# A change to a kernel

A Trainium2 kernel in Tile. Each change is traced through the code before it is run; then its result is given, and at the end why.

## The inputs

From the reference program:

~~~python
D_MODEL = 1024
BATCH = 1
SEQ = 256
DEPTH = 2
N_A_LAYERS = DEPTH // 2
N_B_LAYERS = DEPTH - N_A_LAYERS
POOL_WINDOWS = (2, 4, 8, 16)
N_POOL_GROUPS = len(POOL_WINDOWS)
POOL_GROUP = D_MODEL // N_POOL_GROUPS
HEAD_DIM = 64
N_HEADS = D_MODEL // HEAD_DIM
MOBA_BLOCK = 256
MOBA_TOPK = 3
Q_BLOCK = 128
NUM_BUCKETS = 32
MAX_DISTANCE = 128
D_FF = -(-8 * D_MODEL // (3 * 256)) * 256
EPS = 1e-6
DEPTH_2 = 1
CTX_LEN = 256
GRID_W = 64
HG_HEADS = 4
HG_DK = 128
HG_DV = 128
HG_KEY_WIDTH = HG_HEADS * HG_DK
HG_WIDTH = HG_HEADS * HG_DV
HG_CHUNK = 16
CM_CHUNK = 128
CM_GROUPS = 4
CM_WIDTH = 512
CM_GROUP_DIM = CM_WIDTH // CM_GROUPS
ROWS_PER_CHUNK = CM_CHUNK // GRID_W
SPLIT_IDX = (HG_KEY_WIDTH, 2 * HG_KEY_WIDTH, 3 * HG_KEY_WIDTH, 3 * HG_KEY_WIDTH + HG_WIDTH,
             3 * HG_KEY_WIDTH + 2 * HG_WIDTH, 3 * HG_KEY_WIDTH + 2 * HG_WIDTH + 2 * CM_WIDTH)
D_IN = 3 * HG_KEY_WIDTH + 2 * HG_WIDTH + 2 * CM_WIDTH + 2 * D_MODEL
N_EXPERTS = 64
TOP_K = 8
def setup_inputs(seed=0):
    out = dict(first_inputs(seed))
    for name, value in second_inputs(seed + 1).items():
        if name != "x":
            out[name + "_2"] = value
    return out
def setup_inputs(seed=0):
    import zlib
    import numpy as np
    out = dict(_drawn_inputs(seed))
    spreads = {}
    factors = {'ctx_2': 4.952,
     'c_ctx_2': 5.013,
     'g_post_ffn_2': 4.032,
     'lb_logits_2': 6.733,
     'g_hgrn_out_2': 2.775,
     'cm_ln_b_2': 5.651}
    for name, (base, spread) in spreads.items():
        noise = np.random.default_rng([zlib.crc32(name.encode()), seed]).standard_normal(out[name].shape)
        drawn = base * np.exp(spread * noise) if base else spread * noise
        out[name] = jnp.asarray(drawn.astype(out[name].dtype))
    for name, factor in factors.items():
        out[name] = (out[name] * factor).astype(out[name].dtype)
    return out
~~~

## The kernel

This version passes the check below. Parts that the changes do not touch are left out, as marked.

~~~python
from contextlib import ExitStack
import numpy as np
import concourse.bass as bass
import concourse.tile as tile
from concourse import mybir
from concourse.bass import ds
F32 = mybir.dt.float32
F32R = mybir.dt.float32r
BF = mybir.dt.bfloat16
I32 = mybir.dt.int32
AF = mybir.ActivationFunctionType
ALU = mybir.AluOpType
AX = mybir.AxisListType
# ... lines 14 to 16 left out
D = 1024
T = 256
NF = 22
TAIL = 2
EPS = 1e-6
BIG = 1.0e30
N_EX = 64
# ... lines 24 to 30 stand in the diff
NUNIT = len(UNITS)
def column_plan():
    count = {k: UNITS.count(k) * ROOM[k][0] for k in "HMS"}
    assert sum(count.values()) == N_EX - NFIX and 2 * UNITS[:NFIX // 2].count("F") == NFIX
    at = {"H": 0, "M": count["H"], "S": count["H"] + count["M"]}
    cols, first = [], []
    for k in UNITS[NFIX // 2:]:
        first.append(len(cols))
        for _ in range(ROOM[k][0]):
            cols.extend((at[k], s) for s in range(0, ROOM[k][1], 64))
            at[k] += 1
    return cols, first, count["H"], count["H"] + count["M"]
# ... lines 43 to 47 left out
def weight_plan():
    plan = []
    def ffn(l):
        for fb in range(NF):
            plan.extend([("gate", l, fb), ("up", l, fb)])
            if 0 <= fb - 1 < NF - TAIL:
                plan.append(("down", l, fb - 1))
            if l == 1 and fb in CTX_AT:
                plan.append(CTX_UNITS[CTX_AT.index(fb)])
        plan.extend(("down", l, f) for f in range(NF - TAIL, NF))
# ... lines 58 to 62 left out
    for n, k in (("ff", 4), ("fb", 4), ("hq", 4), ("hi", 4), ("cv", 4), ("cu", 4), ("hg", 4), ("ga", 8), ("gb", 8)):
        plan.extend((n, b) for b in range(k))
    for b in range(4):
        plan.extend([("wa", b), ("wb", b)])
    plan.extend(("out", b) for b in range(8))
    return plan
PLAN = weight_plan()
# ... lines 70 to 76 stand in the diff
F0_SPLITS = (None, None, 0)
POOL_SPLITS = (0, None, 1)
O_SPLITS = (None, None, 0)
O_TAIL = 2
AH2 = 1
FIRST = (3, 3)
# ... lines 83 to 88 left out
LO_PARTS = "vvvvvvvvvvvvvvvgvgvgvgvgvgvgvgvgvgvgvgvgvgvgvgvgvgvgvvvvvvvv"
# ... lines 90 to 92 left out
class Stream:
# ... lines 94 to 104 left out
    def splits(self, upto):
        nc = self.K.nc
        while self.ns <= min(upto, len(PLAN) - 1):
# ... lines 108 to 113 left out
            eng = self.lo or (nc.vector if late < 0 or LO_PARTS[late] == "v" else nc.gpsimd)
            eng.tensor_tensor(l, t, h, op=ALU.subtract)
            self.split[self.ns] = (h, l)
            self.ns += 1
    def get(self, spec, ahead=None):
        assert PLAN[self.nu] == spec, (PLAN[self.nu], spec)
        self.splits(self.nu + (self.ahead if ahead is None else ahead))
# ... lines 121 to 123 left out
class Kern:
    def __init__(self, tc, A, dbg=None):
        self.tc, self.nc, self.A, self.dbg = tc, tc.nc, A, dbg
    def dump(self, name, ap):
        if self.dbg is not None and name in self.dbg:
            self.nc.sync.dma_start(out=self.A["dbg_" + name], in_=ap)
    def psw(self, shape=(128, 512)):
        return self.ps.tile(list(shape), F32, tag="w", bufs=2, name="pw")
    def pst(self, shape=(128, 512)):
        return self.ps.tile(list(shape), F32, tag="t", bufs=2, name="pt")
    def psa(self, shape=(128, 512)):
        return self.ps.tile(list(shape), F32, tag="acc", bufs=4, name="pa")
    def small(self, shape, tag, bufs, dt=F32):
        return self.per.tile(list(shape), dt, tag=tag, bufs=bufs, name=tag)
    def row(self, src, at, n, queue=None):
# ... lines 139 to 152 left out
    def new_ss(self):
        return [self.small([128, 2], "ss", 8) for _ in range(2)]
    def share(self, ss, n):
        self.nc.vector.tensor_scalar(ss[:, 0:1], ss[:, 0:1], 1.0 / n, EPS, op0=ALU.mult, op1=ALU.add)
    def rstd(self, ss, n, shared=False):
        if not shared:
            self.share(ss, n)
        return self.root(ss[:, 1:2], ss[:, 0:1], n)
    def root(self, v, b, n):
# ... lines 162 to 164 left out
        nc.vector.reciprocal(r, r)
        return r
    def newton_rsqrt(self, v, y, t):
        V, P = self.nc.vector, self.nc.gpsimd
        V.tensor_scalar(t.bitcast(I32), v.bitcast(I32), 1, None, op0=ALU.logical_shift_right)
        V.tensor_scalar(y.bitcast(I32), t.bitcast(I32), -1, 0x5F3759DF, op0=ALU.mult, op1=ALU.add)
        for _ in range(3):
# ... lines 172 to 175 left out
    def scaled(self, src, r, g, h, sh=None, eng=None):
        nc = self.nc
        sl = slice(512 * h, 512 * h + 512)
        hx = self.small([128, 512], "hx", 3)
        nc.vector.scalar_tensor_tensor(hx, src[:, sl], r, g[:, sl], op0=ALU.mult, op1=ALU.mult)
        if sh is not None:
            (eng or nc.vector).tensor_tensor(hx, hx, sh[:, sl], op=ALU.add)
# ... lines 183 to 190 left out
    def t4_parts(self, pt, c, h, dst):
# ... lines 192 to 194 left out
        self.nc.vector.tensor_tensor(lo[o], pt, hi[o], op=ALU.subtract)
    def fm(self, out, w, act, nk=8, off=0):
        wh, wl = w
        ah, al = act
        for p, (a, b) in enumerate(((wh, ah), (wl, ah), (wh, al))):
# ... lines 200 to 203 left out
    def tm(self, out, act, k, c, w, lo, n, first, last):
        wh, wl = w
        ah, al = act
        cs = slice(128 * c, 128 * c + 128)
        for p, (a, b) in enumerate(((ah, wh), (ah, wl), (al, wh))):
            self.nc.tensor.matmul(out, a[:, k, cs], b[:, lo:lo + n], start=(first and p == 0), stop=(last and p == 2))
    def rows_product(self, nm, act, n_units, tail=TAIL):
        acc = [[self.psa() for _ in range(2)] for _ in range(2)]
        head, at, ws = n_units - tail, [0], {}
# ... lines 213 to 229 left out
    def boundary(self, rest, res, sums, root, half, hT, fills, ahead=1):
        self.ws.lo = self.nc.gpsimd
# ... lines 232 to 234 left out
        def parts(c, h):
            self.t4_parts(pt[c, h], c, h, hT)
# ... lines 237 to 268 left out
        self.ws.lo = None
        self.late = [lambda r=r: self.ada_post(*r) for r in late if r is not None]
    def boundary_early(self, rest, res, sums, root, half, hT, fills, splits):
# ... lines 272 to 278 left out
        self.ws.lo = self.nc.gpsimd
# ... lines 280 to 287 left out
        ps, posts = {}, []
        def fill(nb, h):
            if h == 0:
                ps[nb] = self.psa()
            post = self.ada_half(nb, ps[nb], h)
            if h == 1:
                posts.append(lambda: self.ada_post(*post))
# ... lines 295 to 310 left out
        self.ws.lo = None
# ... lines 312 to 329 left out
    def run(self):
        tc, nc, A = self.tc, self.nc, self.A
        with ExitStack() as ctx:
            ctx.enter_context(tc.manual_schedule())
            self.per = per = ctx.enter_context(tc.tile_pool(name="per", bufs=1))
            self.ps = ctx.enter_context(tc.tile_pool(name="ps", bufs=1, space=PSUM))
# ... lines 336 to 347 left out
            with ExitStack() as ws_ctx:
# ... lines 349 to 357 left out
                self.ep = ctx.enter_context(tc.tile_pool(name="ep", bufs=1, side="right", reuse_waits="tile"))
# ... lines 359 to 366 left out
        self.sc = self.small([128, 8, 32], "sc", 1)
# ... lines 368 to 371 left out
    def ada_load(self, nb, tile):
        nc, A = self.nc, self.A
        two = lambda src: bass.AP(tensor=src.tensor, offset=src.offset, ap=[[0, 2], [1, 512]])
        at = 32 * (nb % 2)
# ... lines 376 to 391 left out
        ps = psum()
# ... lines 393 to 401 left out
    def ada_post(self, nb, ps, mo, gt):
# ... lines 403 to 406 left out
        if gt is not None:
            nc.vector.scalar_tensor_tensor(mo, mo, 1.0 if kind in (1, 4) else 0.0, gt, op0=ALU.add, op1=ALU.mult)
        at = {0: 1, 1: 0, 2: 4, 3: 5, 4: 6, 5: 7}[kind]
# ... lines 410 to 413 left out
    def lower_bounds(self, p):
# ... lines 415 to 419 left out
        def work():
# ... lines 421 to 423 left out
            nc.vector.tensor_tensor(l0, l0, m, op=ALU.subtract)
            nc.vector.tensor_tensor(l1, l1, m, op=ALU.subtract)
            nc.scalar.activation(l, l, AF.Exp)
            nc.vector.tensor_tensor(m, l0, l1, op=ALU.add)
            nc.vector.reciprocal(m, m)
# ... lines 429 to 450 left out
    def ada_fills(self, *nbs):
        f = [lambda nb=nb: self.ada(nb, self.psa) for nb in nbs]
        return f[:-1], [], f[-1:], []
    def pool_mixer(self, p):
# ... lines 455 to 458 left out
        ps = self.psa()
        for _ in range(NWARM):
            nc.tensor.matmul(ps[:, 0:256], z[:, 0:128], z[:, 0:256], start=True, stop=True)
        hs = [slice(512 * e, 512 * e + 512) for e in range(2)]
        g = self.small([128, 1024], "grow", 3)
        pm = p.tile([128, 4, 384], F32, tag="bias", name="pm")
        def gains(e):
            src = A["norm_mixer"]
            nc.sync.dma_start(out=g[:, hs[e]], in_=bass.AP(tensor=src.tensor, offset=src.offset + 512 * e, ap=[[0, 128], [1, 512]]))
        for c in range(2):
            for sl in hs:
# ... lines 470 to 475 left out
        sc = self.row(A["pool_scale"], 0, 1024, nc.sync)
# ... lines 477 to 485 left out
        def gained(c, e):
            nc.vector.tensor_tensor(h[:, c, hs[e]], x[:, c, hs[e]], g[:, hs[e]], op=ALU.mult)
        r = []
        for c in range(2):
            self.squares(x[:, c, :], ss[c])
            r.append(self.rstd(ss[c], 1024))
# ... lines 492 to 501 left out
        for i in range(4):
            nc.vector.tensor_tensor(pw[:, i], pw[:, i], sc[:, None, 256 * i:256 * i + 256].to_broadcast([128, 2, 256]), op=ALU.mult)
# ... lines 504 to 506 left out
        for b in range(8):
            ps = self.psw([128, 256])
# ... lines 509 to 512 left out
        nc.scalar.activation(self.sc[:, :, 0:2], self.cc, AF.Silu)
        self.warm(AF.Sqrt)
        def rest(c, nb):
            acc = self.psa()
            for gg in range(2):
                grp = 2 * nb + gg
                for cc in range(2):
                    nc.tensor.matmul(acc[:, 256 * gg:256 * gg + 256], dT[:, 2 * grp + cc, 128 * c:128 * c + 128],
                                     pw[:, grp, cc, :], start=(cc == 0), stop=(cc == 1))
# ... lines 522 to 525 left out
        self.dump("x_pool", self.x)
    def ffn(self, l, inside):
# ... lines 528 to 531 left out
        for fb in range(NF):
            ps = self.psw()
# ... lines 534 to 541 left out
            if fb == 1:
                acc.extend([self.psa() for _ in range(2)] for _ in range(2))
            if 0 <= fb - 1 < NF - TAIL:
# ... lines 545 to 550 left out
        self.ws.lo = self.nc.gpsimd
        ws = [self.ws.get(("down", l, f), NF - f + DOWN_AHEAD[l]) for f in range(NF - TAIL, NF)]
        early = ((0, 0), (0, 1), (1, 0))[:FIRST[l]]
        for c, nb in early:
            for f, w in zip(range(NF - TAIL, NF - 1), ws):
                down(f, c, nb, w)
        def rest(c, nb):
            if (c, nb) not in early:
                for f, w in zip(range(NF - TAIL, NF - 1), ws):
                    down(f, c, nb, w)
            down(NF - 1, c, nb, ws[-1])
            return acc[c][nb]
# ... lines 563 to 571 stand in the diff
        nc.scalar.copy(ah[:, 0, :], a)
        nc.gpsimd.tensor_tensor(al[:, 0, :], a, ah[:, 0, :], op=ALU.subtract)
        return ah, al
    def first_ffn(self, p):
        inside = {fb: [] for fb in range(NF)}
        def ada(nb):
            def go():
# ... lines 579 to 591 left out
        inside[1].append(work)
        inside[2].append(store)
        for i, fb in enumerate((6, 9, 12, 15)):
            inside[fb].append(lambda i=i: load_bias(i))
        slots = [0, 1, 3, 4, 7, 10, 13, 14, 16, 17, 18, 19, 20, 21]
        for nb in range(1, 8):
            a, b = slots[2 * nb - 2:2 * nb]
            inside[a].append(load(nb))
            inside[b].append(lambda nb=nb: half[nb]())
            if nb < 6:
                inside[b + 2].append(ada(nb))
        inside[2].append(self.lbt[0])
        inside[3].append(self.lbt[1])
        inside[19].append(rows)
        inside[20].append(rows2)
# ... lines 607 to 610 left out
        self.dump("x_ffn0", self.x)
    def bias_table(self, p):
        nc, A = self.nc, self.A
        oh = p.tile([32, 384], F32, tag="oh", name="oh")
        rb = p.tile([32, 16], F32, tag="rb", name="rb")
        ng = p.tile([16, 384], F32, tag="ng", name="ng")
        nc.gpsimd.dma_start(out=oh, in_=A["bucket"])
# ... lines 618 to 620 left out
        def work():
            ps = self.pst([16, 384])
            nc.tensor.matmul(ps, rb, oh, start=True, stop=True)
# ... lines 624 to 633 left out
    def attention(self, p):
# ... lines 635 to 639 left out
        hq = tuple(p.tile([128, 8, 256], F32R, tag="hq", bufs=2, name="hq") for _ in range(2))
        hx = {}
        for b in range(8):
            ps = self.psw([128, 256])
# ... lines 644 to 652 left out
        qT = [p.tile([128, 8, 256], F32, tag="qT", bufs=2, name="qT") for _ in range(2)]
        nc.gpsimd.memset(qT[0][64:128], 0.0)
        nc.gpsimd.memset(qT[1][0:64], 0.0)
        acc = [[self.psa() for _ in range(2)] for _ in range(2)]
# ... lines 657 to 664 left out
        self.dump("kT", kT)
        self.dump("v", v)
# ... lines 667 to 669 left out
        def queries(b):
            ps = self.psw([128, 256])
# ... lines 672 to 674 left out
        def scores(hp):
            S[hp] = [self.psa([128, 384]) for _ in range(2)]
# ... lines 677 to 680 left out
        def largest(hp):
# ... lines 682 to 688 left out
            for c, sl, n in halves:
                nc.vector.reduce_max(mx[hp][:, c, :], s[hp][:, :, sl], axis=AX.X)
# ... lines 691 to 696 left out
        def divide(hp):
            t, m = s[hp], sm[hp]
            nc.vector.reciprocal(m, m)
            for c, sl, n in halves:
                nc.vector.tensor_tensor(t[:, :, sl], t[:, :, sl], m[:, c, :, None].to_broadcast([128, 2, n]),
                                        op=ALU.mult)
        def turn(hp):
            pts[hp] = []
            for e in range(2):
                pp = (self.psw, self.pst)[e]([128, 384])
# ... lines 707 to 710 left out
                pts[hp].append(t)
        def values(hp):
# ... lines 713 to 719 left out
            nc.vector.tensor_tensor(oT[1][:, hp, :], po, oT[0][:, hp, :], op=ALU.subtract)
        parts = {"e": exps, "s": scores, "l": largest, "d": divide, "v": values, "t": turn}
        late = {"e": 2, "s": 1, "l": 1, "d": 2, "v": 3, "t": 2}
        step = None
        self.ws.lo = nc.gpsimd
# ... lines 725 to 745 left out
    def second_ffn(self, p):
# ... lines 747 to 807 left out
        for nb, at in ADA_AT:
# ... lines 809 to 828 left out
        def states():
            self.S = self.per.tile([128, 2, 4, 128], F32, tag="acc8", name="S")
            for d in range(2):
                ps = self.psw([128, 4, 128])
                for h in range(4):
                    hs = slice(128 * h, 128 * h + 128)
# ... lines 835 to 880 left out
    def tile8(self, shape, dt=F32):
        return self.ep.tile(list(shape), dt, tag="ex", bufs=NEX, name="ex")
# ... lines 883 to 888 left out
    def mixer(self):
# ... lines 890 to 976 left out
        side = branches()
# ... lines 978 to 1065 left out
    def gelu2(self, z, dst=None):
        nc = self.nc
        t = self.scratch()[:, 0:z.shape[-1]]
        dst = t if dst is None else dst
# ... lines 1070 to 1075 left out
    def hgrn(self, kf, qT, vt, cs):
# ... lines 1077 to 1079 left out
        for _ in range(2):
            t = self.tile8([128, 2, 4, 256])
            nc.gpsimd.memset(t, 0.0)
            kq.append((t[:, 0], t[:, 1]))
        bk = self.tile8([128, 2, 4, 256])
        b, kT = bk[:, 0], bk[:, 1]
        at = self.tile8([128, 2, 4, 256])
# ... lines 1087 to 1092 left out
        for d in range(2):
# ... lines 1094 to 1108 left out
            def near():
                K, Q = pair()
                nc.vector.tensor_tensor(blk(Q, 16), blk(b, 16), blk(b, 16)[:, :, mid:mid + 1].to_broadcast([128, 64, 16]),
                                        op=ALU.subtract)
# ... lines 1113 to 1117 left out
            def level(L):
                v = lambda t: flat(t).rearrange("p (m two l) -> p m two l", two=2, l=L)
                M = 512 // L
                lst = L - 1 if d == 0 else 0
                tot = v(b)[:, :, src, lst:lst + 1].to_broadcast([128, M, L])
                K, Q = pair()
                Ks, Qt = v(K)[:, :, src, :], v(Q)[:, :, tgt, :]
                nc.vector.tensor_tensor(Ks, tot, v(b)[:, :, src, :], op=ALU.subtract)
# ... lines 1126 to 1131 left out
            def prod(KQ, m):
                K, Q = KQ
                for c in range(2):
# ... lines 1135 to 1138 left out
                    nc.vector.copy_predicated(at[:, c, :, sl],
                                              m[:, None, :].to_broadcast([128, 4, 128]).bitcast(I32), ps)
# ... lines 1141 to 1148 left out
            yield
            for i, L in enumerate((16, 32, 64, 128)):
                cur = level(L)
                yield
# ... lines 1153 to 1157 left out
            yield
            across(prev)
            yield
            if po is None:
                po = [self.psa() for _ in range(2)]
            for c in range(2):
                sl = slice(128 * c, 128 * c + 128)
                for h in range(4):
                    hs = slice(128 * h, 128 * h + 128)
                    terms = [(at[:, c, h, sl], vt[:, c, hs]), (e1[:, h, sl], self.S[:, d, h, :])]
                    if c == tgt:
                        terms.append((at[:, src, h, sl], vt[:, src, hs]))
                    for j, (l, r) in enumerate(terms):
                        nc.tensor.matmul(po[c][:, hs], l, r, start=first[c],
                                         stop=(d == 1 and h == 3 and j == len(terms) - 1), skip_group_check=True)
                        first[c] = False
            yield
        return po
    def post(self, ctx, ws_ctx):
        nc, x = self.nc, self.x
        V = nc.vector
# ... lines 1179 to 1181 left out
        yg = self.yg
# ... lines 1183 to 1185 left out
        while step():
            pass
        self.warm(AF.Sqrt)
        self.h2 = h2 = self.per.tile([128, 2, 2, 1024], F32R, tag="h16", name="h2")
# ... lines 1190 to 1192 left out
        self.br, self.tri8 = tmp[:, 0:64], tmp[:, 64:128].rearrange("p (a b) -> p a b", a=8)
        lg = tmp[:, 128:256].rearrange("p (c e) -> p c e", c=2)
        br = self.A["b_router"]
        nc.gpsimd.dma_start(out=self.br, in_=bass.AP(tensor=br.tensor, offset=0, ap=[[0, 128], [1, 64]]))
        nc.gpsimd.dma_start(out=self.tri8, in_=self.A["tri8"])
        self.ei = self.small([64, 4], "ei", 1)
        nc.gpsimd.dma_start(out=self.ei, in_=self.A["eidx"])
        self.at = self.small([128, 128], "lower", 1)
        nc.gpsimd.dma_start(out=self.at, in_=self.A["colat"])
        self.loads(3 + NEX - 4)
        hs = [slice(512 * h, 512 * h + 512) for h in range(2)]
        def gain(c, nb, acc):
            V.tensor_tensor(yg[:, c, hs[nb]], acc, GP1[:, hs[nb]], op=ALU.mult)
        def sums(c, h, r):
            sl = hs[h]
            V.scalar_tensor_tensor(x[:, c, sl], yg[:, c, sl], r, x[:, c, sl], op0=ALU.mult, op1=ALU.add)
        def gains(c, h, eng):
            sl = hs[h]
            eng.tensor_tensor(yg[:, c, sl], x[:, c, sl], G2[:, sl], op=ALU.mult)
        def resid(c, h, r, eng):
            sums(c, h, r)
            gains(c, h, eng)
        def sqx(c, h):
            self.square(x[:, c, hs[h]], sx[c][:, h:h + 1])
# ... lines 1217 to 1226 stand in the diff
                pts[c, h] = self.pst([128, 4, 128])
                for k in range(4):
                    nc.tensor.transpose(pts[c, h][:, k, :], yg[:, c, 512 * h + 128 * k:512 * h + 128 * k + 128], self.ident)
        def copies(c, *eng):
            for h in range(2):
                o = h2T[:, 4 * h:4 * h + 4, 128 * c:128 * c + 128]
                eng[h](o, pts[c, h])
# ... lines 1234 to 1245 left out
        acc.append(first(1, 1))
# ... lines 1247 to 1257 left out
        self.eq = ctx.enter_context(self.tc.tile_pool(name="eq", bufs=1, side="left", reuse_waits="tile"))
        self.ep2 = ctx.enter_context(self.tc.tile_pool(name="ep2", bufs=1, side="left", reuse_waits="tile"))
        self.h2T = h2T = self.eq.tile([128, 8, 256], F32, tag="xg", bufs=1, name="h2T")
        self.loads(3 + NEX - 4 + NEX2)
        self.lg, pl = lg, self.psa([128, 2, 64])
        def logits(c):
            for k in range(8):
                nc.tensor.matmul(pl[:, c, :], h2T[:, k, 128 * c:128 * c + 128], wrt[:, k, :], start=(k == 0), stop=(k == 7))
        def scores(c):
            nc.scalar.activation(lg[:, c, :], pl[:, c, :], AF.Sigmoid)
# ... lines 1268 to 1275 left out
        self.shared = self.shared_products()
        self.fill(GU_AT[0])
        for h in range(2):
            second(1, h, r1)
        flip(1)
        copies(1, nc.scalar.copy, nc.scalar.copy)
        choose = self.choices()
# ... lines 1283 to 1293 stand in the diff
        nc = self.nc
# ... lines 1295 to 1307 stand in the diff
            sg = sel[:, c, :].rearrange("p (g e) -> p g e", e=8)
            for i in range(8):
                V.max(m8[:, c, i, :], sg[:, i, :])
            V.tensor_tensor(gs[:, c, :], m8[:, c, :, 0], m8[:, c, :, 1], op=ALU.add)
            V.max(top[:, c, :], gs[:, c, :])
            V.tensor_copy(g8[:, c, 0:4], top[:, c, 0:4])
            V.match_replace(gn[:, c, :], g8[:, c, :], gs[:, c, :], -3.0e38)
            V.tensor_tensor(gn[:, c, :], gn[:, c, :], gs[:, c, :], op=ALU.is_equal)
            V.copy_predicated(sg, gn[:, c, :, None].to_broadcast([128, 8, 8]).bitcast(I32),
                              self.low[:, :, None].to_broadcast([128, 8, 8]))
# ... lines 1318 to 1327 stand in the diff
        pp = self.pst([128, 2, 64])
# ... lines 1329 to 1346 stand in the diff
    def shared_expert(self):
# ... lines 1348 to 1357 stand in the diff
        for c in range(2):
            pt = self.pst([128, 2, 128])
            for f in range(2):
                nc.tensor.transpose(pt[:, f, :], act[c][:, 128 * f:128 * f + 128], self.ident)
            aT.append(keep[:, 256 * c:256 * c + 256].rearrange("p (f t) -> p f t", f=2))
            nc.scalar.copy(aT[c], pt)
        self.acc = [[self.psa() for nb in range(2)] for c in range(2)]
        def down(c, nb):
            for f in range(2):
                nc.tensor.matmul(self.acc[c][nb], aT[c][:, f, :], w[2][:, 1024 * f + 512 * nb:1024 * f + 512 * nb + 512],
                                 start=False, stop=(f == 1), skip_group_check=True)
        self.down = down
        yield
    def placement(self):
        nc, M, ei = self.nc, self.M, self.ei
        V = nc.vector
        tmp = _Arena(self.small([128, 512], "hx", 3))
        t = lambda n: tmp.tile([64, n])
        idx, given, key0 = ei[:, 0:1], ei[:, 2:3], ei[:, 3:4]
        ranks, bases = self.at[0:64, 0:NCOL], self.at[0:64, 64:64 + NCOL]
        n = N_EX - NFIX
        pc = self.pst([64, n + 1])
        for c in range(2):
            nc.tensor.matmul(pc[:, 0:n], self.ones[:, 0:64], M[:, c, 0:n], start=(c == 0), stop=(c == 1))
        for c in range(2):
            nc.tensor.matmul(pc[:, n:n + 1], M[:, c, :], self.ones[:, 0:1], start=(c == 0), stop=(c == 1))
        keys, key, rank, cnt = t(n), t(1), t(1), t(1)
        V.scalar_tensor_tensor(keys, pc[:, 0:n], float(N_EX), self.iota[0:64, 0:n], op0=ALU.mult, op1=ALU.subtract)
        V.scalar_tensor_tensor(key, pc[:, n:n + 1], float(N_EX), key0, op0=ALU.mult, op1=ALU.add)
        V.tensor_scalar(keys, keys, key, None, op0=ALU.is_gt)
        V.reduce_sum(rank, keys, axis=AX.X)
        V.tensor_copy(cnt, pc[:, n:n + 1])
        oe, ob = t(NCOL), t(NCOL)
        V.tensor_scalar(oe, ranks, rank, None, op0=ALU.is_equal)
        V.tensor_tensor(ob, oe, bases, op=ALU.mult)
        yield
# ... lines 1394 to 1400 left out
        V.tensor_tensor(less, less, given, op=ALU.mult)
        V.scalar_tensor_tensor(room, room, -64.0, less, op0=ALU.add, op1=ALU.add)
        V.tensor_tensor(cnt, cnt, room, op=ALU.add)
        self.val = self.small([64, 8], "val", 1)
        V.tensor_scalar(self.val[:, 0:4], self.iota[0:64, 0:4], float(CAP), cnt, op0=ALU.mult, op1=ALU.is_lt)
        V.tensor_scalar(room, room, 1000.0, None, op0=ALU.add)
        V.tensor_scalar(self.val[:, 4:8], self.iota[0:64, 0:4], -float(CAP), room, op0=ALU.mult, op1=ALU.add)
        yield
        self.slotp = self.small([128, 2, NCOL], "slotp", 1)
        self.Wp = self.small([128, 2, NCOL], "Wp", 1)
        yield from self.columns(oe, ob, 0.0, self.slotp, self.Wp, tmp.tile([64, 2, 128]))
    def columns(self, oe, ob, off, slots, W, tt):
        nc = self.nc
        for src, dst in ((self.slot, slots), (self.W, W)):
# ... lines 1415 to 1418 left out
            yield
            px = self.pst(dst.shape)
            for c in range(2):
                nc.tensor.matmul(px[:, c, :], tt[:, c, :], oe, start=True, stop=(dst is W))
                if dst is slots:
                    nc.tensor.matmul(px[:, c, :], self.ones[0:64, :], ob, start=False, stop=True)
            if dst is slots:
# ... lines 1426 to 1428 left out
            yield
    def overflow(self):
        nc, ei, val = self.nc, self.ei, self.val
        tmp = _Arena(self.small([128, 512], "hx", 3))
        t = lambda tag, shape: tmp.tile(list(shape))
        ne = t("ne", (64, 1))
        nc.vector.reduce_sum(ne, val[:, 0:4], axis=AX.X)
        yield
        po = self.pst([64, 1])
        nc.tensor.matmul(po, self.upper[0:64, 0:64], ne, start=True, stop=True)
        oh = t("ohl", (64, 4, NLIST))
        rk = t("rkl", (64, 1))
        for b in range(4):
            nc.vector.tensor_scalar(rk, po, float(b), None, op0=ALU.add)
            nc.vector.tensor_scalar(oh[:, b, :], self.iota[0:64, 0:NLIST], rk, val[:, b:b + 1],
                                    op0=ALU.is_equal, op1=ALU.mult)
        yield
        pe = self.pst([1, NLIST + 1])
        for b in range(4):
            nc.tensor.matmul(pe[:, 0:NLIST], ei[:, 0:1], oh[:, b, :], start=(b == 0), stop=(b == 3))
# ... lines 1449 to 1453 left out
        nc.vector.tensor_tensor(oe, oh[:, 0, :], oh[:, 1, :], op=ALU.add)
        nc.vector.tensor_scalar(ob, oh[:, 0, :], val[:, 4:5], None, op0=ALU.mult)
        for b in range(1, 4):
            if b > 1:
                nc.vector.tensor_tensor(oe, oe, oh[:, b, :], op=ALU.add)
            nc.vector.scalar_tensor_tensor(ob, oh[:, b, :], val[:, 4 + b:5 + b], ob, op0=ALU.mult, op1=ALU.add)
        self.slotx = self.small([128, 2, NLIST], "slotx", 1)
        self.Wx = self.small([128, 2, NLIST], "Wx", 1)
        yield from self.columns(oe, ob, -1000.0, self.slotx, self.Wx, t("tt", (64, 2, 128)))
    def load_unit(self, n):
        u = n - NFIX // 2
        if u < 0:
            idx = [N_EX - NFIX + 2 * n + e for e in range(2)]
        else:
            idx = self.entry(self.plan, FIRST_COL[u], ROOM[UNITS[n]][0])
        self.ex[n] = [[] for _ in idx]
        yield from self.load_experts(idx, self.ex[n])
    def load_experts(self, idx, ws):
        src = self.A["ex"]
        for i in range(3):
            for e, x in enumerate(idx):
# ... lines 1475 to 1477 left out
                ws[e].append(w)
                yield 1
    def entry(self, li, lo, n):
        return [self.nc.values_load(li[0:1, lo + j:lo + j + 1] if isinstance(lo, int) else li[0:1, ds(lo + j, 1)],
                                    engines=[ET.SP], min_val=0, max_val=N_EX - 1) for j in range(n)]
    def tiles(self):
        for i in range(3):
            if i == 2:
                for n in range(DOWN_AT):
                    yield from self.load_unit(n)
                self.wsh.append(self.tile_ex())
            self.nc.sync.dma_start(out=self.wsh[i], in_=self.A["exs"][:, 2048 * i:2048 * i + 2048])
            yield 1
        for n in range(DOWN_AT, NUNIT):
            yield from self.load_unit(n)
    def loads(self, upto):
        if self.nload == 0:
            self.feed = self.tiles()
        while self.nload < upto:
            self.nload += 1
            if next(self.feed, 0) == 0:
                break
    def experts(self):
# ... lines 1501 to 1505 left out
        def onehot(units, iota=self.iota):
            oh = self.small([128, 2, 256], "hx", 3, F32R)
            ow = pair[turn[0] % 2]
            turn[0] += 1
            for j, (slot, W) in enumerate(units):
                n = slot.shape[-1]
                shape = [128, 2, n, 128 // n]
# ... lines 1513 to 1520 stand in the diff
            for k0 in range(0, 8, 2):
                ps = self.pst([128, 2, 256])
                for j in range(2):
                    k = k0 + j
                    for i in range(4):
                        nc.tensor.matmul(ps[:, j, 0:m], self.h2[:, i // 2, i % 2, 128 * k:128 * k + 128],
                                         oh[:, i % 2, 0:m],
# ... lines 1528 to 1532 left out
            return xg, ow
        def front(ws, xg, j, inside={}):
            r, o = 128 // len(ws), 128 * j
            gu = self.psw()
            for k in range(8):
                for f in inside.get(k, ()):
                    f()
# ... lines 1540 to 1548 stand in the diff
            r = 128 // len(ws)
            for c, nb in ((0, 0), (0, 1), (1, 0)):
                scatter(c, nb)
            pt = self.pst([128, 2, 128])
            for f in range(2):
                nc.tensor.transpose(pt[:, f, :], act[:, 128 * f:128 * f + 128], self.ident)
            aT = self.small([128, 2, 128], "al", TAIL + 1)
            nc.scalar.copy(aT, pt)
            pt = self.pst([128, 256])
            for c in range(2):
                nc.tensor.transpose(pt[:, 128 * c:128 * c + 128], ow[:, c, 128 * j:128 * j + 128], self.ident)
            scatter(1, 1)
            sw = self.small([128, 1], "sw", 2)
            oT = self.small([128, 2, 128], "ah", TAIL + 1, F32R)
            nc.vector.reduce_sum(sw, pt, axis=AX.X)
# ... lines 1564 to 1566 left out
            for nb in range(2):
                y = self.psw()
                for f in range(2):
                    for e, w in enumerate(ws):
# ... lines 1571 to 1575 left out
                nc.vector.scalar_tensor_tensor(yl[:, sl], y, sw, yh[:, sl], op0=ALU.mult, op1=ALU.subtract)
            return oT, yh, yl
        def scatter(oT, *y, start=False):
            def go(c, nb, parts=(0, 1)):
                sl = slice(512 * nb, 512 * nb + 512)
                for i in parts:
# ... lines 1582 to 1590 left out
        def columns(n, given):
            u = n - NFIX // 2
            if u < 0:
                sl = slice(N_EX - NFIX + 2 * n, N_EX - NFIX + 2 * n + 2)
                return given[:, :, sl], self.W[:, :, sl]
            sl = slice(FIRST_COL[u], (FIRST_COL + [NCOL])[u + 1])
            return self.slotp[:, :, sl], self.Wp[:, :, sl]
        def two(n, given=None):
            return [columns(n + j, self.slot if given is None else given) for j in range(2)]
# ... lines 1600 to 1624 stand in the diff
                    for nb in range(2):
                        self.down(c, nb)
                GP2 = self.row(self.rows, 7 * 1024, 1024)
            self.loads(done + NEX + NEX2 + 12)
        all4(pend)
        n = nc.values_load(self.li[0:1, NLIST:NLIST + 1], min_val=0, max_val=NLIST - 1)
        with tc.For_i(0, n, 2) as i:
            ws = [[], []]
            for _ in self.load_experts(self.entry(self.li, i, 2), ws):
                pass
            grp = gather(*onehot([(self.slotx[:, :, ds(i, 2)], self.Wx[:, :, ds(i, 2)])]), 1)
            all4(scatter(*back(ws, front(ws, grp[0], 0), grp[1], 0)))
        self.warm(AF.Sqrt)
        acc, x, ss = self.acc, self.x, self.new_ss()
        o = q.tile([128, 2, 1024], F32, tag="xg", bufs=1, name="fo")
# ... lines 1640 to 1658 left out
class _Arena:
    def __init__(self, t):
        self.t, self.at = t, 0
    def tile(self, shape):
        n = int(np.prod(shape[1:]))
        v = self.t[0:shape[0], self.at:self.at + n]
        self.at += n
        assert self.at <= self.t.shape[-1]
        if len(shape) > 2:
            names = "abcd"[:len(shape) - 1]
            v = v.rearrange("p (%s) -> p %s" % (" ".join(names), " ".join(names)),
                            **{k: int(d) for k, d in zip(names, shape[1:])})
        return v
def _prepare(I):
# ... lines 1673 to 1678 left out
    gu, dn = I["w_gate_up"], I["w_down"]
# ... lines 1680 to 1682 left out
    def unit(s):
        k = s[0]
        if k == "gate":
            return fmblk(gu[s[1]], s[2])
        if k == "up":
            return fmblk(gu[s[1]], NF + s[2])
# ... lines 1689 to 1706 left out
        if k in ("wa", "wb"):
            w = I["w_branch_a_2" if k == "wa" else "w_branch_b_2"][0]
            return np.concatenate([fmblk(w, 2 * s[1]), fmblk(w, 2 * s[1] + 1)], axis=1)
# ... lines 1710 to 1717 left out
    A["ex"] = n2(np.concatenate([
        I["w_expert_gu_2"][0].reshape(N_EX, 8, 128, 512).transpose(0, 2, 1, 3).reshape(N_EX, 128, 4096),
        I["w_expert_down_2"][0].reshape(N_EX, 2, 128, 1024).transpose(0, 2, 1, 3).reshape(N_EX, 128, 2048)], axis=2))
    A["exs"] = n2(np.concatenate([sgu.reshape(8, 128, 512).transpose(1, 0, 2).reshape(128, 4096),
                                  sdn.reshape(2, 128, 1024).transpose(1, 0, 2).reshape(128, 2048)], axis=1))
# ... lines 1723 to 1737 left out
    A["cst"] = n2(np.concatenate([np.eye(128), upper, np.ones((128, 128)), iota, np.full((128, 1), -BIG)], axis=1))
    A["lower"] = n2(upper.T)
    pm = np.zeros((256, 4, 256), np.float64)
    for g, win in enumerate((2, 4, 8, 16)):
# ... lines 1742 to 1745 left out
    A["poolm"] = n2(np.concatenate([pm[0:128], pm[128:256, :, 128:256]], axis=2))
# ... lines 1747 to 1750 left out
    oh = np.zeros((32, 384), f32)
    for m in range(127, 383):
        oh[bucket[m], m] = 1.0
    A["bucket"] = oh
# ... lines 1755 to 1758 left out
    same = lambda L: (ar[:, None] // L) == (ar[None, :] // L)
    s, t = ar[:, None], ar[None, :]
    for d in range(2):
# ... lines 1762 to 1764 left out
        for i, L in enumerate((16, 32, 64)):
            mc[:, 3 + 4 * d + i] = same(2 * L) & ~same(L) & le
    wsp = I["w_spatial_2"][0].transpose(2, 0, 1).reshape(128, 512)
    A["mcst"] = n2(np.concatenate([mc.reshape(128, 1280), wsp, np.broadcast_to(I["g_hgrn_out_2"][0], (128, 128))], axis=1))
    tri8 = np.zeros((128, 8, 8), f32)
    tri8[:] = (np.arange(8)[None, :] < np.arange(8)[:, None])[None]
    A["tri8"] = tri8
    ei = np.ones((64, 4), f32)
    ei[:, 0] = np.arange(64)
    ei[:, 2] = ei[:, 0] < N_EX - NFIX
    ei[:, 3] = -ei[:, 0] - 1.0e6 * (1.0 - ei[:, 2])
    at = np.zeros((128, 128), f32)
    at[:, 0:NCOL] = [r for r, _ in COLS]
    at[:, 64:64 + NCOL] = [-s for _, s in COLS]
    A["colat"] = at
    A["eidx"] = ei
    return A
def kernel(**inputs):
# ... lines 1783 to 1789 stand in the diff
        Kern(tc, A).run()
    r = _run(nc, [arrays], core_ids=[0])
    return r.results[0]["out"].reshape(1, T, D)
~~~

## The check

Each version is built for the chip and then run in the instruction-level simulator with its race detector on. The run must end, and the outputs must be finite and agree with the reference within bounds. A version can fail by a data race, a semaphore race, a deadlock, NaN or inf, wrong values, a read of memory that it has not written, or a refusal by the build. The simulator fills memory that was never written with NaN and refuses most reads of bytes that still belong to an earlier tile. Tile gives a tile its slot at its first write; tiles of one tag take their slots in the order in which the code first writes them, while other ready work may be reordered; a deadlock over slots is found when the kernel is built.

## Change 1, to the kernel above

~~~diff
--- before.py
+++ after.py
@@ -24,7 +24,7 @@
 CAP = 64
 NLIST = 32
 NEX = 11
-NEX2 = 6
+NEX2 = 8
 NFIX = 8
 UNITS = "FFFFSSMHMSMMHMSMMHMSMMMHSMMM"
 ROOM = {"F": (2, 64), "H": (1, 128), "M": (2, 64), "S": (4, 32)}
@@ -70,7 +70,7 @@
 GB_LOADS = (0, 0, 1, 1, 1, 3, 2, 2)
 MERGE_LOADS = (2, 3, 3, 3, 4, 4, 4, 5)
 OUT_LOADS = (5, 5, 6, 6)
-GU_AT = (4, 1, 2, 2)
+GU_AT = (2, 1, 4, 2, 3, 4)
 DOWN_AT = 9
 POOL_FILLS, O_FILLS = ((), ((0, 0),), ((0, 1),)), ((), ((9, 0), (9, 1)), ())
 F0_FILLS = (((6, 0), (6, 1)), ((7, 0), (7, 1)), ())
@@ -563,9 +563,9 @@
         return rest
     def swiglu(self, ps):
         nc = self.nc
-        sil = self.small([128, 256], "sil", 2)
+        sil = self.small([128, 256], "sil", 1)
         nc.scalar.activation(sil, ps[:, 0:256], AF.Silu)
-        a = self.small([128, 256], "a32", 2)
+        a = self.small([128, 256], "a32", 1)
         nc.vector.tensor_tensor(a, sil, ps[:, 256:512], op=ALU.mult)
         ah = self.small([128, 1, 256], "ah", TAIL + 1, F32R)
         al = self.small([128, 1, 256], "al", TAIL + 1, F32R)
@@ -1217,10 +1217,12 @@
         def second(c, h, r):
             sl = hs[h]
             V.scalar_tensor_tensor(yg[:, c, sl], yg[:, c, sl], r, sh2[:, sl], op0=ALU.mult, op1=ALU.add)
-        def parts(c):
+        def high(c):
             for sl in hs:
                 nc.scalar.copy(h2[:, 0, c, sl], yg[:, c, sl])
-                nc.gpsimd.tensor_tensor(h2[:, 1, c, sl], yg[:, c, sl], h2[:, 0, c, sl], op=ALU.subtract)
+        def low(c, h, eng):
+            sl = hs[h]
+            eng.tensor_tensor(h2[:, 1, c, sl], yg[:, c, sl], h2[:, 0, c, sl], op=ALU.subtract)
         pts = {}
         def flip(c):
             for h in range(2):
@@ -1283,11 +1285,15 @@
         choose(0)
         self.fill(GU_AT[1])
         logits(1)
-        parts(0)
+        high(0)
+        for h in range(2):
+            low(0, h, V)
         scores(1)
+        high(1)
+        low(1, 1, nc.gpsimd)
         self.warm(AF.Silu)
-        parts(1)
         choose(1)
+        low(1, 0, V)
         self.fill(GU_AT[2])
         self.dump("xl2", x)
     def choices(self):
@@ -1295,13 +1301,11 @@
         V = nc.vector
         tmp = _Arena(self.small([128, 1024], "grow", 3))
         t3 = lambda shape=(128, 2, 64): tmp.tile(list(shape))
-        br, tri8, lg = self.br, self.tri8, self.lg
+        br, lg = self.br, self.lg
         sel, m8, gs, g8, gn = t3(), t3((128, 2, 8, 8)), t3((128, 2, 8)), t3((128, 2, 8)), t3((128, 2, 8))
-        top, rep, wsum = t3((128, 2, 8)), t3(), t3((128, 2))
+        top, rep, self.wsum = t3((128, 2, 8)), t3(), t3((128, 2))
         self.slot1 = t3()
         self.M = M = self.small([128, 2, 64], "M", 1)
-        ws = self.small([128, 2, 2, 64], "sc", 1)
-        self.W, self.slot = W, _ = ws[:, 0], ws[:, 1]
         V.memset(g8[:, :, 4:8], -3.0e38)
         def go(c):
             V.tensor_tensor(sel[:, c, :], lg[:, c, :], br, op=ALU.add)
@@ -1318,10 +1322,6 @@
             V.max(top[:, c, :], sel[:, c, :])
             V.match_replace(rep[:, c, :], top[:, c, :], sel[:, c, :], -3.0e38)
             V.tensor_tensor(M[:, c, :], rep[:, c, :], sel[:, c, :], op=ALU.not_equal)
-            V.tensor_tensor(W[:, c, :], lg[:, c, :], M[:, c, :], op=ALU.mult)
-            V.reduce_sum(wsum[:, c:c + 1], W[:, c, :], axis=AX.X)
-            V.reciprocal(wsum[:, c:c + 1], wsum[:, c:c + 1])
-            V.tensor_scalar(W[:, c, :], W[:, c, :], wsum[:, c:c + 1], 2.5, op0=ALU.mult, op1=ALU.mult)
         return go
     def route(self):
         nc, M = self.nc, self.M
@@ -1329,18 +1329,26 @@
         nc.tensor.matmul(pp[:, 0, :], self.upper, M[:, 0, :], start=True, stop=True)
         nc.tensor.matmul(pp[:, 1, :], self.ones, M[:, 0, :], start=True, stop=False)
         nc.tensor.matmul(pp[:, 1, :], self.upper, M[:, 1, :], start=False, stop=True)
-        for _ in self.shared:
-            pass
         nc.vector.scalar_tensor_tensor(self.slot1, pp, 1.0, M, op0=ALU.add, op1=ALU.mult)
-        self.dump("W", self.W)
+    def weights(self):
+        nc, M, lg, wsum = self.nc, self.M, self.lg, self.wsum
+        ws = self.small([128, 2, 2, 64], "sc", 1)
+        W, slot = ws[:, 0], ws[:, 1]
+        nc.vector.tensor_tensor(W, lg, M, op=ALU.mult)
+        nc.vector.reduce_sum(wsum, W, axis=AX.X)
+        nc.vector.reciprocal(wsum, wsum)
+        nc.vector.scalar_tensor_tensor(W, W, 2.5, wsum[:, :, None].to_broadcast([128, 2, 64]),
+                                       op0=ALU.mult, op1=ALU.mult)
+        nc.vector.tensor_scalar(slot, self.slot1, -1.0, None, op0=ALU.add)
+        self.dump("W", W)
+        self.W, self.slot = W, slot
     def fill(self, n):
         for _ in range(n):
             next(self.shared)
     def shared_products(self):
-        self.gu = []
-        for c in range(2):
-            self.gu.append(self.psw())
-            for k in range(8):
+        self.gu = [self.psa() for _ in range(2)]
+        for k in range(8):
+            for c in range(2):
                 self.nc.tensor.matmul(self.gu[c], self.h2T[:, k, 128 * c:128 * c + 128],
                                       self.wsh[k // 4][:, 512 * (k % 4):512 * (k % 4) + 512], start=(k == 0), stop=(k == 7))
                 yield
@@ -1348,10 +1356,10 @@
         nc, w, gu = self.nc, self.wsh, self.gu
         sil, act, aT = [], [], []
         for c in range(2):
-            sil.append(self.small([128, 256], "sil", 2))
+            sil.append(self.small([128, 256], ("sil", "ah")[c], (1, TAIL + 1)[c]))
             nc.scalar.activation(sil[c], gu[c][:, 0:256], AF.Silu)
         for c in range(2):
-            act.append(self.small([128, 256], "a32", 2))
+            act.append(self.small([128, 256], ("a32", "al")[c], (1, TAIL + 1)[c]))
             nc.vector.tensor_tensor(act[c], sil[c], gu[c][:, 256:512], op=ALU.mult)
         yield
         keep = self.small([128, 1024], "grow", 3)
@@ -1513,8 +1521,14 @@
                 view = lambda t: t[:, :, 128 * j:128 * j + 128].rearrange("p c (n s) -> p c n s", n=n)
                 nc.vector.tensor_tensor(view(oh), iota[:, None, None, 0:128 // n].to_broadcast(shape),
                                         slot[:, :, :, None].to_broadcast(shape), op=ALU.is_equal)
-                nc.gpsimd.tensor_tensor(view(ow), view(oh), W[:, :, :, None].to_broadcast(shape), op=ALU.mult)
+                if W is not None:
+                    nc.gpsimd.tensor_tensor(view(ow), view(oh), W[:, :, :, None].to_broadcast(shape), op=ALU.mult)
             return oh, ow
+        def weighted(oh, ow, units):
+            for j, (_, W) in enumerate(units):
+                n = W.shape[-1]
+                view = lambda t: t[:, :, 128 * j:128 * j + 128].rearrange("p c (n s) -> p c n s", n=n)
+                nc.gpsimd.tensor_tensor(view(ow), view(oh), W[:, :, :, None].to_broadcast([128, 2, n, 128 // n]), op=ALU.mult)
         def gather(oh, ow, n):
             xg = q.tile([128, 8, 256], F32, tag="xg", bufs=1, name="xg")
             m = 128 * n
@@ -1540,9 +1554,9 @@
                 for e, w in enumerate(ws):
                     nc.tensor.matmul(gu[r * e:r * e + r, :], xg[:, k, o + r * e:o + r * e + r],
                                      w[k // 4][:, 512 * (k % 4):512 * (k % 4) + 512], start=(k == 0), stop=(k == 7))
-            sil = self.small([128, 256], "sil", 2)
+            sil = self.small([128, 256], "sil", 1)
             nc.scalar.activation(sil, gu[:, 0:256], AF.Silu)
-            act = self.small([128, 256], "a32", 2)
+            act = self.small([128, 256], "a32", 1)
             nc.vector.tensor_tensor(act, sil, gu[:, 256:512], op=ALU.mult)
             return act
         def back(ws, act, ow, j, scatter=lambda c, nb: None):
@@ -1600,25 +1614,31 @@
         def sides():
             yield from self.placement()
             yield from self.overflow()
-        side = sides()
-        oh, done = onehot(two(0, self.slot1), self.iota1), 2
-        nc.vector.tensor_scalar(self.slot, self.slot1, -1.0, None, op0=ALU.add)
-        self.shared = self.shared_expert()
-        next(self.shared)
+        side, done = sides(), 2
+        given = [self.slot1[:, :, N_EX - NFIX + 2 * n:][:, :, 0:2] for n in range(2)]
+        oh = onehot([(t, None) for t in given], self.iota1)
         for n in range(NUNIT):
             ws = self.ex.pop(n)
             done += 3 * len(ws)
             if n % 2 == 0:
                 grp = gather(*oh, 2)
-            act = front(ws, grp[0], n % 2, {} if n else {1: [lambda: next(self.shared)], 3: [lambda: next(side)],
-                                                           6: [lambda: next(side)]})
+            if n == 0:
+                self.weights()
+                weighted(*oh, two(0))
+                self.fill(GU_AT[3])
+            act = front(ws, grp[0], n % 2, ({3: [lambda: next(side)], 6: [lambda: next(side)]},
+                                            {1: [lambda: next(self.shared)], 4: [lambda: next(self.shared)]}, {})[min(n, 2)])
+            if n == 0:
+                self.fill(GU_AT[4])
             next(side, None)
             if n % 2 == 1 and n + 1 < NUNIT:
                 oh = onehot(two(n + 1))
             pend = scatter(*(back(ws, act, grp[1], n % 2, pend) if n else back(ws, act, grp[1], 0)), start=(n == 0))
             next(side, None)
             if n == 0:
+                self.fill(GU_AT[5])
                 next(side)
+                self.shared = self.shared_expert()
             if n == DOWN_AT:
                 done += 1
                 for c in range(2):
@@ -1783,7 +1803,7 @@
     import concourse.bacc as _bacc
     from concourse.bass_utils import run_bass_kernel_spmd as _run
     arrays = _prepare({k: np.asarray(v) for k, v in inputs.items()})
-    nc = _bacc.Bacc("TRN2", target_bir_lowering=False, num_devices=1)
+    nc = _bacc.Bacc("TRN2", target_bir_lowering=False, num_devices=1, dynamic_dma_scratch_size=2048)
     A = {n: nc.dram_tensor(n, a.shape, mybir.dt.from_np(a.dtype), kind="ExternalInput").ap() for n, a in arrays.items()}
     A["out"] = nc.dram_tensor("out", (T, D), F32, kind="ExternalOutput").ap()
     with tile.TileContext(nc) as tc:
~~~

### Trace

1. Hunks in order.
- `NEX2` 6→8: larger counts for `self.loads`; probably more weight slots in `ep2`.
- `GU_AT` becomes (2,1,4,2,3,4): steps of `self.shared`.
- `swiglu`: tags "sil" and "a32" go to bufs 1.
- `parts` splits into `high` (ScalarE) and `low` (engine passed in); both write `h2`.
- `post` tail: new order of `high`/`low`; three `low` calls move to VectorE.
- `choices`: the "sc" tile and the W arithmetic are removed; `self.wsum` stays in the "grow" arena.
- `route`: the drain of `self.shared` is removed. New `weights` allocates "sc" and writes W and slot.
- `shared_products`: `gu` moves from tag "w" to tag "acc" (bufs 4), loop k outer, c inner.
- `shared_expert`: `sil[1]` takes tag "ah", `act[1]` takes tag "al".
- `onehot` skips `ow` when W is None; new `weighted` writes it.
- `front`: "sil" and "a32" bufs 1.
- `experts` loop: fills at n=0, `shared_expert` steps move to n=1.
- `dynamic_dma_scratch_size=2048`.

2. Does the generator count match? `shared_products` yields 8×2 = 16 times. The new fills sum to 2+1+4+2+3+4 = 16. The printed calls use indices 0, 1, 2 in `post` and 3, 4, 5 in `experts`, each once, provided the old call with index 3 is not also present in hidden lines.
The old tuple had four entries, but only indices 0 to 2 are printed for the old code. The old sum is 9, or 7 without index 3, and the old drain in `route` took the rest, so either reading fits the passing code. An unchanged hidden `fill(GU_AT[3])` would make 18 steps and raise StopIteration; those lines (1268-1275, 1501-1505) are left out. On the printed lines the 16th `next` emits k=7, c=1 with `stop=True`, before `self.shared = self.shared_expert()`.

3. Do the "acc" slots suffice? In `post`, `pl = self.psa(...)` is last read by `scores(1)`. `gu[0]` and `gu[1]` are first written at `fill(GU_AT[0])`: two steps give k=0, c=0 and c=1. That is three live tiles. The four earlier `acc` tiles of the output product feed `gain`, which precedes `second` and `flip` in the data flow, so their release does not wait on these matmuls.
At n=1, k=1, the first `next` reads `gu` with Silu and a multiply and releases both. At k=4 the second `next` creates `self.acc` with four `psa` tiles. All four slots are free by then.

4. When is `self.acc` first written? The call at n=0 is `pend = scatter(*back(...), start=(n == 0))`. `scatter` defines `go(c, nb, ...)`, and `back` invokes its argument as `scatter(c, nb)`. At n=0 `back` gets the default lambda, so nothing is written. At n=1 `back(..., pend)` runs `go` with start true, after `front(1)` has set `self.acc`.
The body of `go` (1582-1590) is left out. The printed structure shows deferred execution, and `down` at n=9 with `start=False` follows those first writes.

5. Does moving `gu` into separate tiles disturb accumulation? The Trainium skill, "PSUM — Partial Sum Buffer", states that a first matmul clears the written-bits of its whole bank on the quadrants it writes. Each `gu[c]` is [128,512] fp32, one full bank of its own, with `start=(k == 0)`. The interleaved gather, route and front matmuls go to tags "t" and "w", other banks, so both groups keep their bits.

6. Do "sil" and "a32" at bufs 1 form a cycle?
- `front(0)` writes sil and act A0. `back(0)` reads A0 through two transposes, all inside n=0.
- n=1, k=1: shared `sil[0]` takes "sil" and is read by the multiply into `act[0]` ("a32", free after `back(0)`).
- k=4: `act[0]` is transposed and released.
- End of `front(1)`: sil and act are written, after those readers in program order.
- For n≥2 and in the `For_i` body, act n is read in `back(n)` before act n+1 is written.
- In `swiglu`, `a` is read only by the copy into `ah` and the subtract into `al`; the function returns those two.
No tile waits on a reader that comes later.

7. Do "ah" and "al" (3 slots each) hold the extra tiles? [128,256] fp32 is 1 KiB per partition, equal to [128,1,256] and [128,2,128].
- "ah": `oT` of n=0 lives until `back(1)`; `sil[1]` lives within k=1; `oT` of n=1 is written while `oT0` may still be live. At most three.
- "al": `aT0`, `act[1]` (freed at k=4), `aT1`.
The tags of `yh` and `yl` sit in lines 1564-1566, left out. They are read with 512-wide slices of a 1024 row, so they are larger than these tiles. The printed users fit.

8. Does the "grow" arena outlive its slot? `wsum` and `slot1` are last read in `weights`, at n=0. `keep` is written at n=1 and `GP2` at n=9, with 3 bufs. The arena layout is unchanged: 128+128+16×3+16+128+2+128 = 578 of 1024. `lg` is now read later, in `weights`; it is a view of `tmp` in `post`, whose tag is left out. Tile holds a tile until its last accessor, so the bytes stay valid.

9. Are W, slot and ow written before their reads?
- `given[n]` is columns 56:58 and 58:60 of `slot1`, shape [128,2,2], the same as the old `columns(0)` and `columns(1)`.
- `weights` follows `gather` at n=0, so W = lg·M·2.5/wsum, the old value up to rounding order. All operands are SBUF on VectorE.
- `weighted(*oh, two(0))` reads `self.W`, set just before, and writes both 128-column halves of `ow`. `back(0)` and `back(1)` read them later.
- `placement` reaches `columns` (reads `self.slot`, `self.W`) only through `next(side)` calls, the first at k=3 of `front(0)`, after `weights`.
- `oh` holds an "hx" slot until `weighted`, which precedes the placement arena's first write.
The count of `side` steps per trip is unchanged.

10. `high`/`low`: for each (c,h) the high copy precedes the subtract: high(0), low(0,0), low(0,1), high(1), low(1,1), low(1,0). All four halves are covered. VectorE writing an F32R low part from two SBUF inputs starting at partition 0 has the form of `splits`, and `low(1,0)` precedes `gather`.

11. Space. The Trainium skill, "SBUF — State Buffer", puts the descriptor scratch at 16 KiB per partition. At 2048 bytes it frees 14,336 bytes; two dropped 1 KiB slots free 2,048 more, for 16,384. Expert tiles are 2048 fp32 = 8,192 bytes (`wsh[i]` loads 2048 columns), so two more slots cost 16,384. The net is zero, apart from unknown side placement. Total use therefore matches the passing version if `NEX2` counts slots.

12. Does the smaller scratch hang the GpSimd DMAs? The Trainium skill, "Debugging Trainium Hangs", names too many Pool-queue descriptors for the carveout as a hang cause. The printed `gpsimd.dma_start` calls are small (128 rows or fewer, one run per row), and the expert loads go through `nc.sync`. The Trainium skill does not say what ring size such transfers need, so this remains a possible fault that the printed lines do not show.

13. Weighing. No certain fault follows from the printed lines. Possible ones, in order met: a build refusal (space balanced to the byte, or a hidden extra fill), a slot deadlock through hidden prefetch lines with `loads(done + NEX + NEX2 + 12)`, and a descriptor ring shortfall. The riskiest new access is the first write of `self.acc` in `back(1)`, closed by `4: [lambda: next(self.shared)]` running after both `gu` readers at k=1. The forecast is a pass.

Verdict before the run: it passes the check (chance of passing: 70 in 100).

### Result

The version deadlocked.

~~~text
DeadlockException: Deadlock detected!
Tile xg_8444 (needed by I-8454, InstTensorCopy from kernel.py::1544) is waiting for a slot of tag 'xg' (without tag= or offset=, a tile's tag is its name) of pool 'eq' (bufs=1); all of that tag's slots are held by h2T_8305.
Tile pt_8465 (needed by I-8466, InstMatmult from kernel.py::1540) is waiting for a slot of tag 't' of pool 'ps' (bufs=2); all of that tag's slots are held by pt_8445, pt_8455.
Tile ex_8595 (needed by I-8596, InstDMACopy from kernel.py::1485) is waiting for a slot of tag 'ex' (without tag= or offset=, a tile's tag is its name) of pool 'ep' (bufs=11); all of that tag's slots are held by ex_7522, ex_7523, ex_7739, ex_7954, ex_8073, ex_8166, ex_8196, ex_8198, ex_8200, ex_8202, ex_8593.
If the tiles on a line above must be live at the same time, raise bufs= for their tag or give some of them another tag.
  line 1809, in kernel: with tile.TileContext(nc) as tc:
~~~

## Trying a fix

The first line of the message says that xg_8444 waits for the only slot of tag 'xg' in pool 'eq', held by h2T_8305. `post` creates `h2T` and `gather` creates `xg` under that tag with bufs=1. Every step of `shared_products` reads `self.h2T`. The fills in `post` take 2+1+4 = 7 of its 16 steps; the other 2+3+4 = 9 now follow `gather` at n=0, two of the three groups also following matmuls of `front` that read `xg`. The PE queue thus needs `xg` before it can release `h2T`. The copies stop, so pt_8445 and pt_8455 fill tag 't' and pt_8465 waits; ex_8595 likely waits for the same stalled readers. Dropping the drain in `route` set it off. The nine steps must precede `gather`; bufs=2 would instead cost 8,192 bytes per partition.

~~~diff
--- before.py
+++ after.py
@@ -71,5 +71,5 @@
 MERGE_LOADS = (2, 3, 3, 3, 4, 4, 4, 5)
 OUT_LOADS = (5, 5, 6, 6)
-GU_AT = (2, 1, 4, 2, 3, 4)
+GU_AT = (2, 1, 4, 9)
 DOWN_AT = 9
 POOL_FILLS, O_FILLS = ((), ((0, 0),), ((0, 1),)), ((), ((9, 0), (9, 1)), ())
@@ -1618,4 +1618,5 @@
         given = [self.slot1[:, :, N_EX - NFIX + 2 * n:][:, :, 0:2] for n in range(2)]
         oh = onehot([(t, None) for t in given], self.iota1)
+        self.fill(GU_AT[3])
         for n in range(NUNIT):
             ws = self.ex.pop(n)
@@ -1626,9 +1627,6 @@
                 self.weights()
                 weighted(*oh, two(0))
-                self.fill(GU_AT[3])
             act = front(ws, grp[0], n % 2, ({3: [lambda: next(side)], 6: [lambda: next(side)]},
                                             {1: [lambda: next(self.shared)], 4: [lambda: next(self.shared)]}, {})[min(n, 2)])
-            if n == 0:
-                self.fill(GU_AT[4])
             next(side, None)
             if n % 2 == 1 and n + 1 < NUNIT:
@@ -1637,5 +1635,4 @@
             next(side, None)
             if n == 0:
-                self.fill(GU_AT[5])
                 next(side)
                 self.shared = self.shared_expert()
~~~

The fills become 2+1+4+9 = 16, all issued before `gather`, so the last printed reader of `h2T` precedes the first write of `xg`, and `wsh[0]` and `wsh[1]` finish their reads there too. The two `gu` tiles stay in tag "acc" until n=1, where both are read before `self.acc` is written. No space is added. Remaining risks are a deadlock hidden behind this one, the prefetch with two more slots, and the smaller DMA scratch; a pass is more likely than not. Chance of passing: 80 in 100.

The patched version read memory that it had not written, or went out of bounds.

~~~text
RuntimeError: Attempt to read data for sbuf tensor h2T_8305 (id: 1167) accessed memory that's potentially conflicting with
  - wland_8132 (line 101, 
~~~

### A second try, on top of the first

The first fault is gone: the deadlock message no longer appears, and one that it hid now shows. A read of h2T_8305 meets bytes still belonging to wland_8132, so `h2T` had not written them; the message is cut after "line 101,". The changed `shared_products` runs k outside and c inside. Its second step, k=0 and c=1, reads columns 128 to 255 of `h2T`. `post` takes two steps at `self.fill(GU_AT[0])`, before `flip(1)` and `copies(1, ...)`, which write those columns. The old c-outer loop took 4+1+2 = 7 steps in `post`, all within the eight of c=0. The new order with GU_AT[0] = 2 set the fault off. Only one step may precede `copies(1, ...)`; moving the second behind it keeps the k-outer order. The other printed fills and `logits(1)` follow that copy.

~~~diff
--- before.py
+++ after.py
@@ -71,5 +71,5 @@
 MERGE_LOADS = (2, 3, 3, 3, 4, 4, 4, 5)
 OUT_LOADS = (5, 5, 6, 6)
-GU_AT = (2, 1, 4, 9)
+GU_AT = (1, 2, 4, 9)
 DOWN_AT = 9
 POOL_FILLS, O_FILLS = ((), ((0, 0),), ((0, 1),)), ((), ((9, 0), (9, 1)), ())
~~~

The only step before `copies(1, ...)` is now k=0, c=0, which reads the half that c=0 also read first in the passing version. Each later step follows both copies in program order, so Tile makes it wait for the writes of what it reads. The sum stays 1+2+4+9 = 16, and all still precede `gather`. No slots change. What remains is a third fault behind these two, such as one in the smaller DMA scratch or the moved `shared_expert`; a pass is likely. Chance of passing: 82 in 100.

The patched version passed the check.

The passing run confirms both cures for the check: the first try's move let the build finish, and `GU_AT = (1, 2, 4, 9)` removed the early read. The patched version was not run on a chip. The patch cures both faults and keeps the k-outer order. It gives up the placement of the last nine products among `weights`, `front` and `back` at n=0. The first try's "The nine steps must precede `gather`" is stricter than the rule: the steps need only stand on the PE queue before the first work there that cannot go on without `xg`. In the message that work is the matmul into pt_8465, the third product of `gather`. Placing all nine before `gather` is enough. The hunks of the first try were run only together, so none is proven alone.

## Why change 1 failed

By the message and the rule in the check, a tile gets its slot at its first write, and where all of the tag's slots are held, only after a holder's last access, here its last reader, has run. Before the change, `for _ in self.shared: pass` in `route` put every such reader ahead of the first `gather`.

The second fault follows another rule: of the writes to its bytes, a read waits only for those that stand before it in program order, and the simulator refuses most reads of bytes that the tile has not yet taken over by a write. The old c-outer loop protected the half of c=1, because its first eight steps read only the half of c=0.

On a chip. The build stops while the instructions are being ordered, so no program exists and nothing reaches a chip.

The trace in hindsight. No step visited tag "xg". Step 1 noted "the drain of `self.shared` is removed", but step 2 checked only the count, "2+1+4+2+3+4 = 16", and not what the drain ordered. Step 5 saw "The interleaved gather, route and front matmuls" and tested only PSUM written-bits. Steps 3 and 6 followed the outputs `gu` and the tags whose bufs changed, assuming that the input `h2T` stays available.

Step 3 also wrote "two steps give k=0, c=0 and c=1", but counted slots and did not ask whether the c=1 half of `h2T` was written by then.

Step 13's "No certain fault follows from the printed lines" is therefore false: the early read of `h2T` stands in them. The deadlock stands in them too, except that the lines which bind `q` in `experts` are left out; the message supplies that `xg` is in pool 'eq', where `h2T` is. The deadlock that it listed, through hidden prefetch lines, is not the cause. The patched version keeps `NEX2 = 8` and `dynamic_dma_scratch_size=2048`, so the space and descriptor doubts do not fail this check.

To carry over. When a change removes a generator's drain, defers its steps or reorders them, list the input tiles that each step reads. Look up their tags: if a later tile can get a slot only when such an input is released, check that no deferred read stands on its queue behind work that waits for that later tile. With a `bufs=1` tag, the next tile of the tag is already such a tile. Then check that every step taken early reads only parts that are already written.
